# A change to a kernel

A Trainium2 kernel in raw Bass. Each change is traced through the code before it is run; then its result is given, and at the end why.

## The inputs

From the reference program:

~~~python
D_MODEL = 1024
BATCH = 1
SEQ = 128
DEPTH = 1
DEC_BATCH = 1
DEC_SEQ = 512
PAST_LEN = 128
GRID_W = 64
GLA_HEADS = 4
GLA_DK = D_MODEL // 16
GLA_DV = D_MODEL // 8
GLA_WIDTH = GLA_HEADS * GLA_DV
GATE_RANK = 16
GATE_NORM = 16.0
CHUNK = 64
POOL_WINDOWS = (2, 4, 8, 16)
POOL_GROUPS = 4
POOL_WIDTH = D_MODEL // 2
POOL_GC = POOL_WIDTH // POOL_GROUPS
MIX_WIDTH = GLA_WIDTH + POOL_WIDTH
N_EXPERTS = 16
CAPACITY_FACTOR = 2
D_FF_EXPERT = ((8 * D_MODEL // 3 + 127) // 128) * 128
SPLITS = (GLA_HEADS * GLA_DK, GLA_HEADS * GLA_DK, GLA_WIDTH, GLA_WIDTH, GATE_RANK, GATE_RANK, POOL_WIDTH)
IN_COLS = sum(SPLITS)
EPS = 1e-6
kernel_name = "hybrid_gla_pool_ecmoe_diffusion_step"
_drawn_inputs = setup_inputs
def setup_inputs(seed: int = 0) -> dict:
    key = jax.random.key(seed)
    ks = jax.random.split(key, 24)
    f32 = jnp.float32
    D = D_MODEL
    nrm = lambda k, shape, s: jax.random.normal(k, shape, f32) * s
    st_shape = (DEC_BATCH, DEPTH, GLA_HEADS, GLA_DK, GLA_DV)
    return {
        "x_prompt": nrm(ks[0], (BATCH, SEQ, D), 1.0),
        "x_sample": nrm(ks[1], (DEC_BATCH, DEC_SEQ, D), 1.0),
        "state_gla_fwd": nrm(ks[2], st_shape, 1.0),
        "state_gla_bwd": nrm(ks[3], st_shape, 1.0),
        "c": nrm(ks[4], (DEC_BATCH, D), 1.0),
        "c_ctx": nrm(ks[5], (D,), 1.0),
        "norm_mix_g": 1.0 + nrm(ks[6], (DEPTH, D), 0.02),
        "w_ada": nrm(ks[7], (DEPTH, D, 6 * D), 0.5 * D ** -0.5),
        "b_ada": nrm(ks[8], (DEPTH, 6 * D), 0.02),
        "w_in": nrm(ks[9], (DEPTH, D, IN_COLS), D ** -0.5),
        "w_a_up_f": nrm(ks[10], (DEPTH, GATE_RANK, GLA_HEADS * GLA_DK), GATE_RANK ** -0.5),
        "b_a_f": nrm(ks[11], (DEPTH, GLA_HEADS * GLA_DK), 0.1),
        "w_a_up_b": nrm(ks[12], (DEPTH, GATE_RANK, GLA_HEADS * GLA_DK), GATE_RANK ** -0.5),
        "b_a_b": nrm(ks[13], (DEPTH, GLA_HEADS * GLA_DK), 0.1),
        "gla_norm_g": 1.0 + nrm(ks[14], (DEPTH, GLA_DV), 0.02),
        "w_pool": nrm(ks[15], (DEPTH, POOL_GROUPS, POOL_GC, POOL_GC), POOL_GC ** -0.5),
        "pool_scale": 1.0 + nrm(ks[16], (DEPTH, POOL_WIDTH), 0.1),
        "w_out": nrm(ks[17], (DEPTH, MIX_WIDTH, D), MIX_WIDTH ** -0.5),
        "norm_ffn_g": 1.0 + nrm(ks[18], (DEPTH, D), 0.02),
        "w_router": nrm(ks[19], (DEPTH, D, N_EXPERTS), D ** -0.5),
        "w_e_gate": nrm(ks[20], (DEPTH, N_EXPERTS, D, D_FF_EXPERT), D ** -0.5),
        "w_e_up": nrm(ks[21], (DEPTH, N_EXPERTS, D, D_FF_EXPERT), D ** -0.5),
        "w_e_down": nrm(ks[22], (DEPTH, N_EXPERTS, D_FF_EXPERT, D), D_FF_EXPERT ** -0.5),
        "final_norm_g": 1.0 + nrm(ks[23], (D,), 0.02),
    }
def setup_inputs(seed=0):
    import zlib
    import numpy as np
    out = dict(_drawn_inputs(seed))
    spreads = {}
    factors = {'state_gla_fwd': 8.0,
     'state_gla_bwd': 8.0,
     'gla_norm_g': 8.0,
     'norm_ffn_g': 8.0,
     'final_norm_g': 2.905}
    for name, (base, spread) in spreads.items():
        noise = np.random.default_rng([zlib.crc32(name.encode()), seed]).standard_normal(out[name].shape)
        drawn = base * np.exp(spread * noise) if base else spread * noise
        out[name] = __import__('jax').numpy.asarray(drawn.astype(out[name].dtype))
    for name, factor in factors.items():
        out[name] = (out[name] * factor).astype(out[name].dtype)
    return out
~~~

## The kernel

This version passes the check below. Parts that the changes do not touch are left out, as marked.

~~~python
from contextlib import ExitStack
import concourse.bass as bass
from concourse import mybir
F32 = mybir.dt.float32
F32R = mybir.dt.float32r
U32 = mybir.dt.uint32
ALU = mybir.AluOpType
ACT = mybir.ActivationFunctionType
AX_X = mybir.AxisListType.X
P = 128
D = 1024
KD = D // P
L_LAT, L_CTX = 512, 128
T_LAT = L_LAT // P
TILES = T_LAT + 1
NTOK = L_LAT + L_CTX
LAT, CTX = 0, 1
HEADS, DK, DV, CHUNK = 4, 64, 128, 64
# ... lines 19 to 22 left out
EXPERTS = 16
FF = 2816
CAP_LAT, CAP_CTX = 2 * L_LAT // EXPERTS, 2 * L_CTX // EXPERTS
SLOTS = CAP_LAT + CAP_CTX
EPS = 1e-6
UNIT = 2048
RING = 11
PRE_RING = 3
SPLIT = 3
# ... lines 32 to 39 left out
PRE = [("ada", b, kh) for b in range(ADA_FIRST) for kh in range(2)]
WIN_BLOCKS = (0, 512, 1568, 1024)
# ... lines 42 to 60 left out
K_ID, K_TRIF, K_TRIB, K_POOL, K_COLS = 0, 128, 256, 384, 384 + 8 * 128
# ... lines 62 to 76 left out
    before = [q for q in range(j - 1, j - 5, -1) if q >= 0 and split_slot(q) == split_slot(j)]
# ... lines 78 to 84 left out
def build(nc, x_prompt, x_sample, state_fwd, state_bwd, c, c_ctx, norm_mix_g, w_ada, b_ada, w_in,
# ... lines 86 to 89 left out
    with ctx:
        base = (nc.sbuf_base + 63) // 64 * 64
        KB = 1024
# ... lines 93 to 95 left out
        SPL = RAW + RING * UNIT * 4
        DR = SPL + 2 * SPLIT * UNIT * 4
        EX = DR + 40 * KB
        def at(name, shape, dt, offset):
            return nc.alloc_sbuf_tensor_at(name, shape, dt, offset=offset)
# ... lines 101 to 117 left out
        modT = keep("modT", [P, 48, 2])
        modP = keep("modP", [P, 4, 2])
        scaleA = keep("scaleA", [P, KD, 2])
        scaleF = keep("scaleF", [P, KD, 2])
        eps = keep("eps", [P, 1])
        ss = keep("ss", [P, 20])
        rstd = keep("rstd", [P, 20])
# ... lines 125 to 141 left out
        S = at("S", [P, 24, HP, DV], F32, ST)
# ... lines 143 to 152 left out
        attn = at("attn", [P, TILES, HEADS, P], F32, HT + 10 * KB)
        eb = at("eb", [P, 2, 4, P], F32, HT + 20 * KB)
        enb = at("enb", [P, 2, 4, P], F32, HT + 24 * KB)
        kint = at("kint", [P, 2, 4, P], F32, HT + 28 * KB)
        kstT = at("kstT", [P, 2, 4, P], F32, HT + 32 * KB)
        kst = at("kst", [P, 2, 4, P], F32, HT + 36 * KB)
        on = at("on", [P, TILES, HEADS, P], F32, HT + 20 * KB)
        pT = at("pT", [P, 4, NTOK], F32, HT + 30 * KB)
        ojunk = at("ojunk", [P, P], F32, DR)
        wtmp = at("wtmp", [P, 512], F32, EX + K_POOL * 4)
        junk2 = at("junk2", [P, D], F32, EX + K_COLS * 4)
        xn2 = at("xn2", [P, TILES, D], F32, HT)
        xT = at("xT", [P, KD, P], F32, HT + 20 * KB)
        w_hix = at("w_hix", [P, UNIT], F32R, HT + 24 * KB)
        w_lox = at("w_lox", [P, UNIT], F32R, HT + 32 * KB)
        wrtS = at("wrtS", [P, 2, KD, EXPERTS], F32, wza_at)
# ... lines 169 to 182 stand in the diff
        prT = at("prT", [EXPERTS, NTOK], F32, ST + 20 * KB)
        pr = at("pr", [P, TILES, EXPERTS], F32, tk)
        prm = at("prm", [P, TILES], F32, tk + 320)
        prs = at("prs", [P, TILES], F32, tk + 352)
        gv = at("gv", [EXPERTS, SLOTS], F32, tk + 384)
        gi = at("gi", [EXPERTS, SLOTS], U32, tk + 704)
        gif = at("gif", [EXPERTS, SLOTS], F32, tk + 1024)
        gateT = at("gateT", [SLOTS, EXPERTS], F32, tk + 1344)
        idxT = at("idxT", [SLOTS, EXPERTS], U32, tk + 1408)
# ... lines 192 to 194 left out
        brow = at("brow", [2, EXPERTS], F32, tk + 1568)
        acc_sb = at("acc_sb", [P, TILES, D], F32, HT)
        fin_g = at("fin_g", [P, D], F32, HT + 20 * KB)
        fjunk = at("fjunk", [P, D], F32, HT + 24 * KB)
        ident = const[:, K_ID:K_ID + P]
# ... lines 200 to 203 left out
        bank = [ctx.enter_context(nc.psum_tensor(f"bank{n}", [P, 512], F32)) for n in range(8)]
# ... lines 205 to 220 left out
        xs_dram = nc.dram_tensor("xs_dram", (NTOK, D), F32).ap()
        xn2_dram = nc.dram_tensor("xn2_dram", (NTOK, D), F32).ap()
        acc_dram = nc.dram_tensor("acc_dram", (NTOK, D), F32).ap()
        def sem(name):
            return ctx.enter_context(nc.semaphore(name))
        vec_in, const_in = map(sem, ("vec_in", "const_in"))
        x_in = [sem(f"x_in{t}") for t in range(TILES)]
        small_in, up_in, state_in, xs_out, x_back, fin_in = map(sem, ("small_in", "up_in", "state_in", "xs_out", "x_back", "fin_in"))
        raw_full = [sem(f"raw_full{n}") for n in range(RING)]
        acc_out, xn2_out, xg_in, scattered, fin_n, out_done = map(sem, (
            "acc_out", "xn2_out", "xg_in", "scattered", "fin_n", "out_done"))
        acc_back = [sem(f"acc_back{t}") for t in range(TILES)]
# ... lines 233 to 238 stand in the diff
        mod_row, mod_ps, mod_done, gate_ps, gate_sb, gatef_sb = map(sem, ("mod_row", "mod_ps", "mod_done", "gate_ps", "gate_sb", "gatef_sb"))
        xT_ps, hl_done, hc_done, h_hi, h_lo = map(sem, ("xT_ps", "hl_done", "hc_done", "h_hi", "h_lo"))
        wza_h, wza_l, za_ps, za_sb = map(sem, ("wza_h", "wza_l", "za_ps", "za_sb"))
        la_ps, la_abs, la_exp, la_min, la_ln, la_done = map(sem, ("la_ps", "la_abs", "la_exp", "la_min", "la_ln", "la_done"))
        win_ps, evac_act, evac_dve = map(sem, ("win_ps", "evac_act", "evac_dve"))
        g_s1, g_exp, g_kst, g_attn, g_kstT, g_mask, g_kcopy, g_kv, g_kvs = map(sem, (
            "g_s1", "g_exp", "g_kst", "g_attn", "g_kstT", "g_mask", "g_kcopy", "g_kv", "g_kvs"))
        scan_done, o_ps, o_sq, o_rt, o_n = map(sem, ("scan_done", "o_ps", "o_sq", "o_rt", "o_n"))
        p_ps, p_sb, m_ps, m_hi, m_lo = map(sem, ("p_ps", "p_sb", "m_ps", "m_hi", "m_lo"))
        wo_ps, wo_ev, x2_sq, x2_rt, x2_n = map(sem, ("wo_ps", "wo_ev", "x2_sq", "x2_rt", "x2_n"))
# ... lines 249 to 255 stand in the diff
            "silu_done", "hid_done", "hidT_ps", "hidT_h", "hidT_l", "y_done", "gate_set"))
        y_free = sem("y_free")
        f_sq, f_rt, f_done = map(sem, ("f_sq", "f_rt", "f_done"))
        def rows(ap):
            return ap.rearrange("(k p) n -> p k n", p=P)
        def pre_source(n):
            kind, b, kh = PRE[n]
            if kind == "ada":
                w, c0 = w_ada[0], b * 512
            elif kind == "win":
                w, c0 = w_in[0], WIN_BLOCKS[b]
            else:
                w, c0 = w_out[0], b * 512
            return rows(w[kh * 512:(kh + 1) * 512, c0:c0 + 512])
        def expert_source(e, first, kind, g, h):
# ... lines 271 to 293 left out
        def tile_rows(dram, s):
            lo, hi = (0, L_LAT) if s == LAT else (L_LAT, NTOK)
# ... lines 296 to 298 left out
        def _(sp):
            def load(dst, src, done):
                sp.dma_start(dst, src).then_inc(done, 16)
# ... lines 302 to 306 left out
            for n in range(NPRE):
# ... lines 308 to 312 left out
                if n == WOUT0:
                    sp.wait_ge(g_s1, TILES)
                    sp.dma_start(gate_f[:, :], b_ada[0:1, 5 * D:6 * D].broadcast_to([SLOTS, D])).then_inc(gate_bias, 16)
                if n == FRONT - 1:
                    load(wza[:, :, :], rows(w_in[0, :, 1536:1568]), small_in)
                    load(wpool[:, :, :], w_pool[0].rearrange("g c d -> c g d"), small_in)
                    load(wrt[:, :, :], rows(w_router[0]), small_in)
            def expert_load(u, j, e, first):
                kind, g, h = u
                parts, _ = unit_shape(kind, g)
                load(raw[:, raw_slot(j), :].rearrange("p (k n) -> p k n", k=parts),
                     expert_source(e, first, kind, g, h), raw_full[raw_slot(j)])
            def fill(j):
                n = j + LEAD
                if EXP_SLOTS[n % RING] < PRE_RING and n < RING:
                    sp.wait_ge(lo_done, pre_last(EXP_SLOTS[n]) + 1)
                elif n == PRE_RING:
                    sp.wait_ge(wo_ps, 2 * T_LAT)
# ... lines 331 to 337 stand in the diff
                    sp.wait_ge(acc_out, 16 * TILES)
                elif n == 6:
                    sp.wait_ge(xg_in, 16)
# ... lines 341 to 348 left out
            with sp.Fori(0, EXPERTS - 2) as i:
# ... lines 350 to 352 left out
            for j in range(len(LAST)):
                sp.wait_ge(lo_done, unit(j - RING, EXPERTS - 1) + 1)
                expert_load(LAST[j], j, EXPERTS - 1, 0)
            sp.wait_ge(lo_done, unit(len(LAST), EXPERTS - 1))
            sp.dma_start(fin_g[:, :], final_norm_g.unsqueeze(0).broadcast_to([P, D])).then_inc(fin_in, 16)
            sp.wait_ge(scattered, 16 * EXPERTS)
# ... lines 359 to 366 left out
        def _(pool):
# ... lines 368 to 372 left out
            nc.gpsimd.memset(eps[:, :], EPS).then_inc(cleared, 1)
# ... lines 374 to 387 left out
            pool.dma_start(tile_rows(xs_dram, LAT), x_all[:, 0:T_LAT, :]).then_inc(xs_out, 16)
# ... lines 389 to 404 left out
            pool.dma_start(x2[:, 0:T_LAT, :], tile_rows(xs_dram, LAT)).then_inc(x_back, 16)
            pool.dma_start(x2[:, T_LAT, :], x_prompt[0]).then_inc(x_back, 16)
            for t in range(TILES):
                tok = slice(t * P, (t + 1) * P)
                pool.wait_ge(wo_ev, 2 * t + 2)
                pool.dma_start(acc_dram[tok, :], x2[:, t, :]).then_inc(acc_out, 16)
# ... lines 411 to 420 stand in the diff
                    pool.wait_ge(xe_ps, 2 * i + 2)
                    pool.wait_ge(xg_in, 16 * i + 16)
                    nc.gpsimd.tensor_copy(idx_g[:, :], idxT[:, bass.ds(i + 1, 1)]).then_inc(pool_step, 1)
# ... lines 424 to 432 left out
                nc.gpsimd.indirect_dma_start(
                    out=acc_dram[:, :], out_offset=bass.IndirectOffsetOnAxis(ap=idx_s[:, 0:1], axis=0),
                    in_=yrow[:, :], in_offset=None,
                    compute_op=ALU.add).then_inc(scattered, 16)
# ... lines 437 to 444 left out
        def _(act):
# ... lines 446 to 455 left out
            def high(u):
# ... lines 457 to 459 left out
                hi = w_hi[:, u % SPLIT, :] if pre_split(u) < SPLIT else w_hix[:, :]
                nc.scalar.copy(hi, raw[:, pre_slot(u), :]).then_inc(hi_done, 1)
# ... lines 462 to 464 left out
            nc.scalar.copy(vecT[:, :], bank[7][:, 0:V_ROWS]).then_inc(vecT_sb, 1)
# ... lines 466 to 468 left out
            nc.scalar.copy(cond[:, :, 0:2], silu_c[:, :].rearrange("p (s k) -> p k s", s=2)).then_inc(cond_hi, 1)
            def square(t):
# ... lines 471 to 473 left out
                nc.scalar.activation(rstd[:, t:t + 1], ss[:, t:t + 1], ACT.Sqrt, bias=eps[:, :], scale=1.0 / D).then_inc(x_rt, 1)
            def turned(t):
# ... lines 476 to 478 left out
                nc.scalar.copy(hT[:, 0:4, t * P:(t + 1) * P], bank[2 * (t % 2)][:, :].rearrange("p (k n) -> p k n", k=4)).then_inc(xT_act, 1)
            def mod_rows(b):
# ... lines 481 to 483 left out
                nc.scalar.copy(modrow[:, b % 2, :], ada_bank(b)[0:4, :]).then_inc(mod_row, 1)
# ... lines 485 to 507 left out
            nc.scalar.copy(wza_hi[:, :, 0:2 * RANK], wza[:, :, :]).then_inc(wza_h, 1)
            mod_rows(3)
            for k in range(KD):
                act.wait_ge(hl_done, k + 1)
                act.wait_ge(hc_done, k + 1)
                nc.scalar.copy(hT_hi[:, k, :], hT[:, k, :]).then_inc(h_hi, 1)
# ... lines 514 to 545 left out
            for t in range(TILES):
# ... lines 547 to 551 left out
                nc.scalar.copy(kst[:, t % 2], bank[6][:, :].rearrange("p (c t) -> p c t", c=4)).then_inc(g_kcopy, 1)
# ... lines 553 to 557 left out
                for ch in range(2):
                    act.wait_ge(g_kv, 2 * t + ch + 1)
                    kv = bank[7 - ch][:, :].rearrange("p (a h v) -> p a h v", a=2, h=HP)
                    for direction in range(2):
                        slot = state_slot(t, ch, direction, False)
                        nc.scalar.copy(S[:, slot], kv[:, direction]).then_inc(g_kvs, 1)
                high(ADA0 + 4 + 2 * t)
            for t in range(TILES):
                act.wait_ge(p_ps, t + 1)
                nc.scalar.copy(pT[:, :, t * P:(t + 1) * P], bank[5 + t % 2][:, :].rearrange("p (g t) -> p g t", g=4)).then_inc(p_sb, 1)
# ... lines 568 to 576 left out
            nc.scalar.activation(rstd[:, :], ss[:, :], ACT.Sqrt, bias=eps[:, :], scale=1.0 / DV).then_inc(o_rt, 1)
            for q in range(4):
                act.wait_ge(gate_ps, q + 1)
                nc.scalar.copy(gate_a[:, q // 2, q % 2 * 512:q % 2 * 512 + 512], bank[5 + q % 2][:, :]).then_inc(gate_sb, 1)
# ... lines 581 to 591 left out
            def square_row(t):
# ... lines 593 to 595 left out
                nc.scalar.activation(rstd[:, t:t + 1], ss[:, t:t + 1], ACT.Sqrt, bias=eps[:, :], scale=1.0 / D).then_inc(x2_rt, 1)
            def turned_row(t, q):
# ... lines 598 to 600 left out
                nc.scalar.copy(xT[:, 4 * q:4 * q + 4, :], bank[4 + q][:, :].rearrange("p (k n) -> p k n", k=4)).then_inc(xt_act, 1)
# ... lines 602 to 605 left out
            for t in range(1, T_LAT):
                turned_row(t - 1, 0)
                square_row(t)
            for t in range(T_LAT - 1):
# ... lines 610 to 615 stand in the diff
            turned_row(T_LAT, 0)
            turned_row(T_LAT, 1)
            exps(T_LAT)
            for h in range(2):
                act.wait_ge(grow_ps, h + 1)
                nc.scalar.copy(gate_row[:, h, :], bank[2 + h][0:2, :]).then_inc(grow_sb, 1)
            def high_of(j, i):
                act.wait_ge(raw_full[raw_slot(j)], raw_need(j, i))
                act.wait_ge(unit_used, unit(slot_free(j), i) + 1)
                nc.scalar.copy(hi_slot(j), raw[:, raw_slot(j), :]).then_inc(hi_done, 1)
            def high_first(j):
                act.wait_ge(raw_full[raw_slot(j)], raw_need(j, 0))
                if j < -1:
                    act.wait_ge(unit_used, [u for u in range(NPRE) if pre_split(u) == split_slot(j)][-1] + 1)
                else:
                    act.wait_ge(grow_ps, 2)
# ... lines 632 to 638 stand in the diff
                nc.scalar.activation(sg[:, g % 2, 0:w], bank[g % 2][0:SLOTS, 0:w], ACT.Silu).then_inc(silu_done, 1)
# ... lines 640 to 646 stand in the diff
                        hidden_high(j // 6, i)
                    if j in (7, 13, 19, 25):
                        silu(j // 6, j - 4, i)
                    if j == 27:
                        hidden_high(4, i)
                    if j == 28:
                        if not last:
                            act.wait_ge(unit_used, unit(25, i) + 1)
                            rows_high(i + 1)
# ... lines 656 to 658 left out
                    if j == 34:
                        silu(0, 31, i)
                    high_of(j, i)
                if last:
# ... lines 663 to 669 stand in the diff
            high_of(2, 0)
            with act.Fori(0, EXPERTS - 1) as i:
                expert(i, False)
            expert(EXPERTS - 1, True)
            act.wait_ge(fin_in, 16)
            for t in range(TILES):
# ... lines 676 to 678 left out
                nc.scalar.activation(rstd[:, t:t + 1], ss[:, t:t + 1], ACT.Sqrt, bias=eps[:, :], scale=1.0 / D).then_inc(f_rt, 1)
        @block.vector
        def _(dve):
# ... lines 682 to 691 left out
            def low(u):
                dve.wait_ge(hi_done, u + 1)
                hi, lo = (w_hi[:, u % SPLIT, :], w_lo[:, u % SPLIT, :]) if pre_split(u) < SPLIT else (w_hix[:, :], w_lox[:, :])
                nc.vector.tensor_tensor(lo, raw[:, pre_slot(u), :], hi, ALU.subtract).then_inc(lo_done, 1)
            def place(t):
                dve.wait_ge(x_in[t], 32)
                nc.vector.tensor_tensor(x_all[:, t, :], x_all[:, t, :], pos_sb[:, t, :], ALU.add).then_inc(x_pos, 1)
            def norm(t):
                dve.wait_ge(x_rt, t + 1)
                step(nc.vector.reciprocal(rstd[:, t:t + 1], rstd[:, t:t + 1]))
                nc.vector.tensor_scalar(xn[:, t, :], x_all[:, t, :], rstd[:, t:t + 1], None, ALU.mult).then_inc(x_norm, 1)
# ... lines 703 to 706 left out
            def mod_columns(b):
# ... lines 708 to 713 left out
                nc.vector.tensor_tensor(modT[:, 4 * b:4 * b + 4, :], modP[:, :, :], q[:, :, 2:4], ALU.add).then_inc(mod_done, 1)
            dve.wait_ge(cond_hi, 1)
            nc.vector.tensor_tensor(cond[:, :, 2:4], silu_c[:, :].rearrange("p (s k) -> p k s", s=2), cond[:, :, 0:2], ALU.subtract).then_inc(cond_lo, 1)
# ... lines 717 to 745 left out
            nc.vector.scalar_tensor_tensor(out=scaleA[:, :, :], in0=modT[:, 8:16, :], scalar=1.0, in1=gm, op0=ALU.add, op1=ALU.mult).then_inc(mod_done, 1)
# ... lines 747 to 749 left out
            def modulated(k):
                for s, lo, hi, done in ((LAT, 0, L_LAT, hl_done), (CTX, L_LAT, NTOK, hc_done)):
                    nc.vector.tensor_scalar(hT[:, k, lo:hi], hT[:, k, lo:hi], scaleA[:, k, s:s + 1],
                                            modT[:, k, s:s + 1], ALU.mult, ALU.add).then_inc(done, 1)
            modulated(0)
            dve.wait_ge(wza_h, 1)
            nc.vector.tensor_tensor(wza_lo[:, :, 0:2 * RANK], wza[:, :, :], wza_hi[:, :, 0:2 * RANK], ALU.subtract).then_inc(wza_l, 1)
            for k in range(KD):
# ... lines 758 to 760 left out
                nc.vector.tensor_tensor(hT_lo[:, k, :], hT[:, k, :], hT_hi[:, k, :], ALU.subtract).then_inc(h_lo, 1)
                if k in (3, 6):
                    low(8 + k // 3)
            for b in range(4):
# ... lines 765 to 776 left out
                if b == 1:
                    for t in range(TILES):
                        dve.wait_ge(la_ln, t + 1)
                        dve.wait_ge(la_min, t + 1)
                        nc.vector.tensor_tensor(la[:, t, :], la[:, t, :], lt[:, t, :], ALU.subtract).then_inc(la_done, 1)
# ... lines 782 to 866 left out
            for t in range(TILES):
# ... lines 868 to 871 left out
                nc.vector.tensor_tensor(on[:, t], on[:, t], proj[:, t, 3, :].rearrange("p (h v) -> p h v", h=HEADS), ALU.mult).then_inc(o_n, 1)
            for m in range(2 * HEADS):
# ... lines 874 to 876 left out
                nc.vector.scalar_tensor_tensor(out=mix[:, 0:T_LAT, 1, m, :], in0=mix_bank(m).rearrange("p (t n) -> p t n", t=T_LAT),
                                               scalar=scale, in1=mix[:, 0:T_LAT, 0, m, :], op0=ALU.mult, op1=ALU.subtract).then_inc(m_lo, 1)
                if h == HEADS - 1:
                    dve.wait_ge(m_hi, m + 1 + HEADS + (4 if m >= HEADS else 0))
                    for q in range(HEADS):
                        col = vecT[:, V_GGLA:V_GGLA + 1] if m < HEADS else vecT[:, V_PSC + q:V_PSC + q + 1]
                        nc.vector.scalar_tensor_tensor(out=mix[:, T_LAT, 1, m - 3 + q, :], in0=mix_ctx(m - 3 + q),
                                                       scalar=col, in1=mix[:, T_LAT, 0, m - 3 + q, :], op0=ALU.mult, op1=ALU.subtract).then_inc(m_lo, 1)
            dve.wait_ge(mod_done, ADA_SPLIT + 1)
            gf = vecT[:, V_GFFN:V_GFFN + KD].unsqueeze(2).broadcast_to([P, KD, 2])
            nc.vector.scalar_tensor_tensor(out=scaleF[:, :, :], in0=modT[:, 32:40, :], scalar=1.0, in1=gf, op0=ALU.add, op1=ALU.mult).then_inc(mod_done, 1)
            dve.wait_ge(mod_done, ADA_SPLIT + 2)
            for st in (LAT, CTX):
                nc.vector.tensor_tensor(wrtS[:, st], wrt[:, :, :], scaleF[:, :, st].unsqueeze(2).broadcast_to([P, KD, EXPERTS]), ALU.mult).then_inc(wrt_set, 1)
            low(WOUT0 + 3)
            dve.wait_ge(brow_ps, 1)
            nc.vector.tensor_copy(brow[:, :], bank[6][0:2, 0:EXPERTS]).then_inc(brow_set, 1)
            dve.wait_ge(gate_sb, 4)
            dve.wait_ge(x_back, 32)
            def residual(t, half):
                cols = slice(half * 512, half * 512 + 512)
                if t < T_LAT:
                    dve.wait_ge(wo_ps, 2 * t + half + 1)
                else:
                    dve.wait_ge(unit_used, WOUT0 + 2 * half + 2)
                step(nc.vector.tensor_tensor(wtmp[:, :], bank[2 * (t % 2) + half][:, :], gate_a[:, CTX if t == T_LAT else LAT, cols], ALU.mult))
                nc.vector.tensor_tensor(x2[:, t, cols], x2[:, t, cols], wtmp[:, :], ALU.add).then_inc(wo_ev, 1)
                dve.wait_ge(wo_ev, 2 * t + half + 1)
            def norm2(t):
                dve.wait_ge(x2_rt, t + 1)
                step(nc.vector.reciprocal(rstd[:, t:t + 1], rstd[:, t:t + 1]))
                nc.vector.tensor_scalar(xn2[:, t, :], x2[:, t, :], rstd[:, t:t + 1], None, ALU.mult).then_inc(x2_n, 1)
# ... lines 909 to 913 left out
            def less_max(t):
# ... lines 915 to 917 left out
                nc.vector.tensor_scalar(pr[:, t, :], lg, prm[:, t:t + 1], None, ALU.subtract).then_inc(r_sub, 1)
            def share(t):
                dve.wait_ge(r_exp, t + 1)
                step(nc.vector.reciprocal(prs[:, t:t + 1], prs[:, t:t + 1]))
                nc.vector.tensor_scalar(pr[:, t, :], pr[:, t, :], prs[:, t:t + 1], None, ALU.mult).then_inc(r_pr, 1)
# ... lines 923 to 941 left out
            less_max(T_LAT - 1)
            share(T_LAT - 1)
            dve.wait_ge(r_prT, 1)
# ... lines 945 to 953 stand in the diff
                    less_max(T_LAT)
                if r == 6:
                    share(T_LAT)
            dve.wait_ge(r_prT, 2)
            step(nc.vector.tensor_copy(prT[:, L_LAT:NTOK], bank[7][0:EXPERTS, P:2 * P]))
            for r in range(CAP_CTX // 8):
                best(L_LAT, CAP_LAT + 8 * r, r == CAP_CTX // 8 - 1)
            step(nc.vector.tensor_copy(gif[:, :], gi[:, :]))
# ... lines 962 to 968 stand in the diff
                nc.vector.tensor_tensor(lo_slot(j), raw[:, raw_slot(j), :], hi_slot(j), ALU.subtract).then_inc(lo_done, 1)
            def modulate(i, q):
                dve.wait_ge(xe_ps, 2 * i + q + 1)
                ps = bank[5][:, 0:4 * SLOTS].rearrange("p (k s) -> p k s", k=4)
                for s, lo, hi in ((LAT, 0, CAP_LAT), (CTX, CAP_LAT, SLOTS)):
                    nc.vector.tensor_tensor(xem[:, 4 * q:4 * q + 4, lo:hi], ps[:, :, lo:hi],
                                            scaleF[:, 4 * q:4 * q + 4, s].unsqueeze(2).broadcast_to([P, 4, hi - lo]), ALU.mult).then_inc(xe_mul, 1)
                if q == 0:
                    return
                dve.wait_ge(xe_mul, 4 * i + 4)
                for s, lo, hi in ((LAT, 0, CAP_LAT), (CTX, CAP_LAT, SLOTS)):
                    nc.vector.tensor_tensor(xem[:, :, lo:hi], xem[:, :, lo:hi],
# ... lines 981 to 987 stand in the diff
                nc.vector.tensor_tensor(hid[:, g % 2, 0:w], sg[:, g % 2, 0:w], bank[6 + g % 2][0:SLOTS, 0:w], ALU.mult).then_inc(hid_done, 1)
# ... lines 989 to 996 stand in the diff
                dve.wait_ge(y_free, i + 1)
                for half in range(2):
                    cols = slice(half * 512, half * 512 + 512)
                    nc.vector.scalar_tensor_tensor(out=yrow[:, cols], in0=bank[2 + half][0:SLOTS, :], scalar=gate_cur[:, :],
                                                   in1=gate_f[:, cols], op0=ALU.mult, op1=ALU.mult).then_inc(y_done, 1)
                dve.wait_ge(y_done, 2 * i + 4)
            def expert(i, last):
                nc.vector.tensor_copy(gate_cur[:, :], gateT[:, bass.ds(i, 1)]).then_inc(gate_set, 1)
                for j in range(3, len(LAST) if last else EXP_UNITS + 3):
# ... lines 1006 to 1009 left out
                    if j in (18, 24) and not last:
                        modulate(i + 1, j // 24)
                    if j == 27:
                        hidden_low(4, i)
                    if j == 28:
                        if not last:
                            rows_low(i + 1)
# ... lines 1017 to 1023 left out
                    low_of(j, i)
                if last:
                    hidden_low(5, i)
                    weigh(i, True)
# ... lines 1028 to 1043 stand in the diff
            low_of(2, 0)
            with dve.Fori(0, EXPERTS - 1) as i:
                expert(i, False)
            expert(EXPERTS - 1, True)
            dve.wait_ge(fin_in, 16)
            for t in range(TILES):
                dve.wait_ge(f_rt, t + 1)
                step(nc.vector.reciprocal(rstd[:, t:t + 1], rstd[:, t:t + 1]))
                nc.vector.scalar_tensor_tensor(out=acc_sb[:, t, :], in0=acc_sb[:, t, :], scalar=rstd[:, t:t + 1], in1=fin_g[:, :],
                                               op0=ALU.mult, op1=ALU.mult).then_inc(f_done, 1)
        @block.tensor
        def _(pe):
            def product(out, xh, xl, wh, wl, first, last):
                nc.tensor.matmul(out, xh, wh, start=first, stop=False)
                nc.tensor.matmul(out, xh, wl, start=False, stop=False)
# ... lines 1059 to 1069 left out
            nc.tensor.transpose(bank[7][:, 0:V_ROWS], vecs[:, :], ident[0:V_ROWS, 0:V_ROWS]).then_inc(vecT_ps, 1)
            pe.wait_ge(cond_hi, 1)
            pe.wait_ge(cond_lo, 1)
            def ada(b):
# ... lines 1074 to 1079 left out
                for kh in range(2):
                    split_ready(u0 + kh)
                    wh, wl = parts(u0 + kh, 4)
# ... lines 1083 to 1133 left out
            for kh in range(2):
                split_ready(WIN0 + kh)
                wh, wl = parts(WIN0 + kh, 4)
# ... lines 1137 to 1148 left out
            for b in range(1, 4):
                for kh in range(2):
                    u = WIN0 + 2 * b + kh
                    split_ready(u)
                    wh, wl = parts(u, 4)
# ... lines 1154 to 1231 left out
            for t in range(TILES):
                for h in range(HEADS):
                    hp, r = h // 2, slice(h % 2 * DK, h % 2 * DK + DK)
                    cols = slice(h * DV, (h + 1) * DV)
# ... lines 1236 to 1274 left out
            def mixed(t, half, kh, ks):
                u = WOUT0 + 2 * half + kh
                if t == 0:
                    split_ready(u)
                if t >= 2 and kh == 0 and ks[0] == 0:
                    pe.wait_ge(wo_ev, 2 * (t - 2) + half + 1)
                wh, wl = parts(u, 4)
                for k in ks:
                    kk = 4 * kh + k
                    last = product(bank[2 * (t % 2) + half][:, :], mix[:, t, 0, kk, :], mix[:, t, 1, kk, :], wh[:, k, :], wl[:, k, :], kk == 0, kk == KD - 1)
                if ks[-1] == 3:
                    if t == TILES - 1:
                        last.then_inc(unit_used, 1)
                    elif kh == 1:
                        last.then_inc(wo_ps, 1)
            def turn_row(t):
                pe.wait_ge(x2_n, t + 1)
                for q in range(2):
                    if t >= 1:
                        if q == 0:
                            pe.wait_ge(xt_act, t)
                        else:
                            pe.wait_ge(xt_dve, t)
                    for k in range(4):
                        last = nc.tensor.transpose(bank[4 + q][:, k * P:(k + 1) * P], xn2[:, t, (4 * q + k) * P:(4 * q + k + 1) * P], ident)
                    last.then_inc(xt_ps, 1)
            def logits(t):
                st = CTX if t == T_LAT else LAT
                if t == 0:
                    pe.wait_ge(wrt_set, 2)
                    pe.wait_ge(brow_set, 1)
                if t < T_LAT:
                    pe.wait_ge(xt_act, t + 1)
                    pe.wait_ge(xt_dve, t + 1)
                else:
                    pe.wait_ge(xt_act, t + 2)
                out = bank[7][:, t * EXPERTS:(t + 1) * EXPERTS]
# ... lines 1312 to 1327 stand in the diff
                mixed(t, 0, 0, every)
                mixed(t, 0, 1, every)
                if t >= 1:
                    turn_row(t - 1)
                mixed(t, 1, 0, every)
                mixed(t, 1, 1, every)
# ... lines 1334 to 1365 stand in the diff
                else:
                    pe.wait_ge(xe_mul, 4 * i + 2)
                for k in range(4):
                    last = nc.tensor.transpose(bank[5][:, k * SLOTS:(k + 1) * SLOTS], xg[:, (4 * q + k) * P:(4 * q + k + 1) * P],
                                               ident[0:SLOTS, 0:SLOTS])
                last.then_inc(xe_ps, 1)
            def slot_parts(j, k):
                return [w.rearrange("p (k n) -> p k n", k=k) for w in (hi_slot(j), lo_slot(j))]
# ... lines 1374 to 1380 stand in the diff
                    kk = n_k * h + k
                    nc.tensor.matmul(out, xe_hi[:, kk, :], wh[:, k, :], start=kk == 0, stop=False)
                    nc.tensor.matmul(out, xe_lo[:, kk, :], wh[:, k, :], start=False, stop=False)
                pe.wait_ge(lo_done, unit(j, i) + 1)
                for k in range(n_k):
                    last = nc.tensor.matmul(out, xe_hi[:, n_k * h + k, :], wl[:, k, :], start=False, stop=h == n_u - 1 and k == n_k - 1)
                last.then_inc(unit_used, 1)
            def turn_hidden(g, i):
                pe.wait_ge(hid_done, i * GROUPS + g + 1)
                for q in range(unit_shape("up", g)[1] // P):
                    last = nc.tensor.transpose(bank[4][:, q * SLOTS:(q + 1) * SLOTS], hid[:, g % 2, q * P:(q + 1) * P],
                                               ident[0:SLOTS, 0:SLOTS])
                last.then_inc(hidT_ps, 1)
            def down(g, h, j, i):
                wh, wl = slot_parts(j, 2)
                if h == 0:
                    pe.wait_ge(hidT_l, i * GROUPS + g + 1)
                if g == 0 and h == 0:
                    pe.wait_ge(y_done, 2 * i + 2)
                pe.wait_ge(hi_done, unit(j, i) + 1)
# ... lines 1401 to 1413 stand in the diff
                for j, (kind, g, h) in enumerate(LAST if last else BODY):
                    if kind == "down":
                        if last and g == GROUPS - 1:
# ... lines 1417 to 1419 left out
                    if kind == "next_gate" and h == 0:
                        pe.wait_ge(xe_l, i + 2)
                    into(kind.removeprefix("next_"), g, h, j, i)
# ... lines 1423 to 1426 left out
                    if j == 29:
                        turn_hidden(5, i)
                    if j in (14, 20) and not last:
# ... lines 1430 to 1437 stand in the diff
            expert(EXPERTS - 1, True)
_INS = ["x_prompt", "x_sample", "state_gla_fwd", "state_gla_bwd", "c", "c_ctx", "norm_mix_g", "w_ada", "b_ada", "w_in",
        "w_a_up_f", "b_a_f", "w_a_up_b", "b_a_b", "gla_norm_g", "w_pool", "pool_scale", "w_out", "norm_ffn_g",
        "w_router", "w_e_gate", "w_e_up", "w_e_down", "final_norm_g"]
_OUTS = [(1, L_CTX, D), (1, L_LAT, D), (1, 1, HEADS, DK, DV), (1, 1, HEADS, DK, DV)]
def shape_constants():
# ... lines 1444 to 1450 left out
    for g, w in enumerate(POOLS):
        for s, seg in ((LAT, GRID_W), (CTX, L_CTX)):
            start = i // seg * seg
            lo = np.maximum(i - w // 2, start)
            hi = np.minimum(i - w // 2 + w - 1, start + seg - 1)
# ... lines 1456 to 1480 left out
~~~

## The check

Each version is built for the chip and then run in the instruction-level simulator with its race detector on. The run must end, and the outputs must be finite and agree with the reference within bounds. A version can fail by a data race, a semaphore race, a deadlock, NaN or inf, wrong values, a read of memory that it has not written, or a refusal by the build. The simulator fills memory that was never written with NaN and refuses most reads of bytes that still belong to an earlier tile.

## Change 1, to the kernel above

~~~diff
--- before.py
+++ after.py
@@ -169,14 +169,14 @@
         ada_raw = at("ada_raw", [P, 4, UNIT], F32, DR)
         gate_row = at("gate_row", [2, 2, 512], F32, modrow_at)
         xg = at("xg", [SLOTS, D], F32, EX + K_COLS * 4)
-        xem = at("xem", [P, KD, SLOTS], F32, DR + 32 * KB)
-        xe_hi = at("xe_hi", [P, KD, SLOTS], F32R, DR + 32 * KB + 2560)
-        xe_lo = at("xe_lo", [P, KD, SLOTS], F32R, DR + 32 * KB + 5120)
+        xem = at("xem", [P, KD, SLOTS], F32, DR + 28 * KB)
+        xe_hi = at("xe_hi", [P, KD, P], F32R, DR + 32 * KB)
+        xe_lo = at("xe_lo", [P, KD, P], F32R, DR + 36 * KB)
         sg = at("sg", [SLOTS, 2, GROUP], F32, DR)
         hid = at("hid", [SLOTS, 2, GROUP], F32, DR + 4 * KB)
-        hT2_hi = at("hT2_hi", [P, 2, 4, SLOTS], F32R, DR + 8 * KB)
-        hT2_lo = at("hT2_lo", [P, 2, 4, SLOTS], F32R, DR + 8 * KB + 2560)
-        yrow = at("yrow", [SLOTS, D], F32, DR + 14 * KB)
+        hT2_hi = at("hT2_hi", [P, 2, 4, P], F32R, DR + 8 * KB)
+        hT2_lo = at("hT2_lo", [P, 2, 4, P], F32R, DR + 12 * KB)
+        yrow = at("yrow", [SLOTS, D], F32, DR + 16 * KB)
         w_hi3 = at("w_hi3", [P, UNIT], F32R, DR + 20 * KB)
         w_lo3 = at("w_lo3", [P, UNIT], F32R, late)
         tk = EX + K_COLS * 4 + 4 * KB
@@ -233,6 +233,7 @@
         hi_done, lo_done, unit_used = map(sem, ("hi_done", "lo_done", "unit_used"))
         act_step, dve_step, pool_step = map(sem, ("act_step", "dve_step", "pool_step"))
         cleared, pool_turn = sem("cleared"), sem("pool_turn")
+        padded = sem("padded")
         vecT_ps, vecT_sb, cond_hi, cond_lo = map(sem, ("vecT_ps", "vecT_sb", "cond_hi", "cond_lo"))
         x_pos, x_sq, x_rt, x_norm = map(sem, ("x_pos", "x_sq", "x_rt", "x_norm"))
         xT_act, xT_dve = map(sem, ("xT_act", "xT_dve"))
@@ -249,7 +250,9 @@
         xt_ps, xt_act, xt_dve, lg_ps, wrt_set, brow_ps, brow_set = map(sem, (
             "xt_ps", "xt_act", "xt_dve", "lg_ps", "wrt_set", "brow_ps", "brow_set"))
         r_sub, r_exp, r_pr, r_prT = map(sem, ("r_sub", "r_exp", "r_pr", "r_prT"))
-        ada_in, gate_bias, grow_ps, grow_sb, x2_rc = map(sem, ("ada_in", "gate_bias", "grow_ps", "grow_sb", "x2_rc"))
+        ada_in = [sem(f"ada_in{q}") for q in range(4)]
+        gate_bias, grow_ps, grow_sb, x2_rc = map(sem, ("gate_bias", "grow_ps", "grow_sb", "x2_rc"))
+        x0_mod, x0_h, x0_l, primed = map(sem, ("x0_mod", "x0_h", "x0_l", "primed"))
         topk, idx_ps, idx_sb = map(sem, ("topk", "idx_ps", "idx_sb"))
         xe_ps, xe_mul, xe_mod, xe_h, xe_l = map(sem, ("xe_ps", "xe_mul", "xe_mod", "xe_h", "xe_l"))
         silu_done, hid_done, hidT_ps, hidT_h, hidT_l, y_done, gate_set = map(sem, (
@@ -331,7 +334,7 @@
                     for q in range(4):
                         b, kh = divmod(q, 2)
                         c0 = (ADA_SPLIT + b) * 512
-                        load(ada_raw[:, q, :].rearrange("p (k n) -> p k n", k=4), rows(w_ada[0, kh * 512:(kh + 1) * 512, c0:c0 + 512]), ada_in)
+                        load(ada_raw[:, q, :].rearrange("p (k n) -> p k n", k=4), rows(w_ada[0, kh * 512:(kh + 1) * 512, c0:c0 + 512]), ada_in[q])
                     sp.wait_ge(unit_used, NPRE)
                 elif n == 5:
                     sp.wait_ge(x2_n, TILES)
@@ -411,10 +414,16 @@
                 pool.wait_ge(x2_n, t + 1)
                 pool.dma_start(xn2_dram[tok, :], xn2[:, t, :]).then_inc(xn2_out, 16)
             pool.wait_ge(xn2_out, 16 * TILES)
-            pool.wait_ge(idx_sb, 2)
+            pool.wait_ge(idx_sb, 1)
             nc.gpsimd.indirect_dma_start(
                 out=xg[:, :], out_offset=None, in_=xn2_dram[:, :],
                 in_offset=bass.IndirectOffsetOnAxis(ap=idxT[:, 0:1], axis=0)).then_inc(xg_in, 16)
+            pool.wait_ge(grow_ps, 2)
+            for t in (xe_hi, xe_lo):
+                nc.gpsimd.memset(t[:, :, SLOTS:P].bitcast(F32), 0.0).then_inc(padded, 1)
+            for t in (hT2_hi, hT2_lo):
+                for g in range(2):
+                    nc.gpsimd.memset(t[:, g, :, SLOTS:P].bitcast(F32), 0.0).then_inc(padded, 1)
             steps0 = n[0]
             def rows_of(i, last):
                 if not last:
@@ -610,6 +619,7 @@
                 exps(t)
             turned_row(T_LAT - 1, 0)
             exps(T_LAT - 1)
+            nc.scalar.activation(rstd[:, TILES:TILES + 1], eps[:, :], ACT.Sqrt).then_inc(primed, 1)
             square_row(T_LAT)
             act.wait_ge(x2_rc, 1)
             nc.scalar.activation(xn2[:, T_LAT, :], x2[:, T_LAT, :], ACT.Copy, scale=rstd[:, T_LAT:TILES]).then_inc(x2_n, 1)
@@ -632,7 +642,7 @@
                 nc.scalar.copy(hi_slot(j), raw[:, raw_slot(j), :]).then_inc(hi_done, 1)
             def rows_high(i):
                 act.wait_ge(xe_mod, 2 * i + 2)
-                nc.scalar.copy(xe_hi[:, :, :], xem[:, :, :]).then_inc(xe_h, 1)
+                nc.scalar.copy(xe_hi[:, :, 0:SLOTS], xem[:, :, :]).then_inc(xe_h, 1)
             def silu(g, done, i):
                 w = unit_shape("up", g)[1]
                 act.wait_ge(unit_used, unit(done, i) + 1)
@@ -640,7 +650,7 @@
             def hidden_high(g, i):
                 n_k = unit_shape("up", g)[1] // P
                 act.wait_ge(hidT_ps, i * GROUPS + g + 1)
-                nc.scalar.copy(hT2_hi[:, g % 2, 0:n_k], bank[4][:, 0:n_k * SLOTS].rearrange("p (c s) -> p c s", c=n_k)).then_inc(hidT_h, 1)
+                nc.scalar.copy(hT2_hi[:, g % 2, 0:n_k, 0:SLOTS], bank[4][:, 0:n_k * SLOTS].rearrange("p (c s) -> p c s", c=n_k)).then_inc(hidT_h, 1)
             def expert(i, last):
                 for j in range(3, len(LAST) if last else EXP_UNITS + 3):
                     if j in (5, 11, 17, 23):
@@ -663,7 +673,10 @@
                     hidden_high(5, i)
             for j in range(-LEAD, 0):
                 high_first(j)
-            rows_high(0)
+            act.wait_ge(x0_mod, 2)
+            nc.scalar.copy(xe_hi[:, 0:4, 0:SLOTS], xem[:, 0:4, :]).then_inc(x0_h, 1)
+            act.wait_ge(xe_mod, 2)
+            nc.scalar.copy(xe_hi[:, 4:8, 0:SLOTS], xem[:, 4:8, :]).then_inc(xe_h, 1)
             high_of(0, 0)
             high_of(1, 0)
             silu(0, -1, 0)
@@ -945,9 +958,9 @@
             step(nc.vector.tensor_copy(prT[:, 0:L_LAT], bank[6][0:EXPERTS, :]))
             for r in range(CAP_LAT // 8):
                 best(0, 8 * r, r == CAP_LAT // 8 - 1)
-                if r == 0:
+                if r == 1:
                     residual(T_LAT, 1)
-                if r == 1:
+                if r == 2:
                     dve.wait_ge(x2_rt, TILES)
                     nc.vector.reciprocal(rstd[:, T_LAT:TILES], rstd[:, T_LAT:TILES]).then_inc(x2_rc, 1)
                 if r == 5:
@@ -962,7 +975,8 @@
             nc.vector.tensor_scalar(gif[:, CAP_LAT:SLOTS], gif[:, CAP_LAT:SLOTS], float(L_LAT), None, ALU.add).then_inc(topk, 1)
             dve.wait_ge(idx_ps, 1)
             nc.vector.tensor_copy(idxT[:, :], bank[1][0:SLOTS, EXPERTS:2 * EXPERTS]).then_inc(idx_sb, 1)
-            nc.vector.tensor_copy(gateT[:, :], bank[1][0:SLOTS, 0:EXPERTS]).then_inc(idx_sb, 1)
+            dve.wait_ge(idx_ps, 2)
+            nc.vector.tensor_copy(gateT[:, :], bank[0][0:SLOTS, 0:EXPERTS]).then_inc(idx_sb, 1)
             dve.wait_ge(idx_sb, 2)
             def low_of(j, i):
                 dve.wait_ge(hi_done, unit(j, i) + 1)
@@ -981,7 +995,7 @@
                                             modT[:, 24:32, s].unsqueeze(2).broadcast_to([P, KD, hi - lo]), ALU.add).then_inc(xe_mod, 1)
             def rows_low(i):
                 dve.wait_ge(xe_h, i + 1)
-                nc.vector.tensor_tensor(xe_lo[:, :, :], xem[:, :, :], xe_hi[:, :, :], ALU.subtract).then_inc(xe_l, 1)
+                nc.vector.tensor_tensor(xe_lo[:, :, 0:SLOTS], xem[:, :, :], xe_hi[:, :, 0:SLOTS], ALU.subtract).then_inc(xe_l, 1)
             def hidden(g, i):
                 w = unit_shape("up", g)[1]
                 dve.wait_ge(silu_done, i * GROUPS + g + 1)
@@ -989,8 +1003,8 @@
             def hidden_low(g, i):
                 n_k = unit_shape("up", g)[1] // P
                 dve.wait_ge(hidT_h, i * GROUPS + g + 1)
-                nc.vector.tensor_tensor(hT2_lo[:, g % 2, 0:n_k], bank[4][:, 0:n_k * SLOTS].rearrange("p (c s) -> p c s", c=n_k),
-                                        hT2_hi[:, g % 2, 0:n_k], ALU.subtract).then_inc(hidT_l, 1)
+                nc.vector.tensor_tensor(hT2_lo[:, g % 2, 0:n_k, 0:SLOTS], bank[4][:, 0:n_k * SLOTS].rearrange("p (c s) -> p c s", c=n_k),
+                                        hT2_hi[:, g % 2, 0:n_k, 0:SLOTS], ALU.subtract).then_inc(hidT_l, 1)
             def weigh(i, last):
                 dve.wait_ge(unit_used, unit((len(LAST) if last else EXP_UNITS) - 1, i) + 1)
                 dve.wait_ge(gate_set, i + 1)
@@ -1028,16 +1042,29 @@
             dve.sem_inc(y_done, 2)
             for j in range(-LEAD, -1):
                 low_of(j, 0)
+            for q in range(2):
+                part_mod = x0_mod if q == 0 else xe_mod
+                dve.wait_ge(xe_ps, q + 1)
+                ps = bank[5][:, 0:4 * SLOTS].rearrange("p (k s) -> p k s", k=4)
+                ks = slice(4 * q, 4 * q + 4)
+                for s, lo, hi in ((LAT, 0, CAP_LAT), (CTX, CAP_LAT, SLOTS)):
+                    nc.vector.tensor_tensor(xem[:, ks, lo:hi], ps[:, :, lo:hi],
+                                            scaleF[:, ks, s].unsqueeze(2).broadcast_to([P, 4, hi - lo]), ALU.mult).then_inc(xe_mul, 1)
+                dve.wait_ge(xe_mul, 2 * q + 2)
+                for s, lo, hi in ((LAT, 0, CAP_LAT), (CTX, CAP_LAT, SLOTS)):
+                    nc.vector.tensor_tensor(xem[:, ks, lo:hi], xem[:, ks, lo:hi],
+                                            modT[:, 24 + 4 * q:28 + 4 * q, s].unsqueeze(2).broadcast_to([P, 4, hi - lo]), ALU.add).then_inc(part_mod, 1)
+            dve.wait_ge(x0_h, 1)
+            nc.vector.tensor_tensor(xe_lo[:, 0:4, 0:SLOTS], xem[:, 0:4, :], xe_hi[:, 0:4, 0:SLOTS], ALU.subtract).then_inc(x0_l, 1)
+            dve.wait_ge(xe_h, 1)
+            nc.vector.tensor_tensor(xe_lo[:, 4:8, 0:SLOTS], xem[:, 4:8, :], xe_hi[:, 4:8, 0:SLOTS], ALU.subtract).then_inc(xe_l, 1)
+            low_of(-1, 0)
             dve.wait_ge(gate_bias, 16)
             for half in range(2):
                 cols = slice(half * 512, half * 512 + 512)
                 dve.wait_ge(gate_ps, 5 + half)
                 nc.vector.tensor_tensor(gate_f[:, cols], gate_f[:, cols], bank[2 + half][0:SLOTS, :], ALU.add).then_inc(gatef_sb, 1)
             dve.wait_ge(gatef_sb, 2)
-            modulate(0, 0)
-            modulate(0, 1)
-            rows_low(0)
-            low_of(-1, 0)
             low_of(0, 0)
             low_of(1, 0)
             hidden(0, 0)
@@ -1312,16 +1339,16 @@
                 for k in range(KD):
                     nc.tensor.matmul(out, xT[:, k, :], wrtS[:, st, k, :], start=k == 0, stop=False)
                 nc.tensor.matmul(out, ident[0:2, st:st + 1].broadcast_to([2, P]), brow[:, :], start=False, stop=True).then_inc(lg_ps, 1)
-            def gate_rows(b, kh):
+            def gate_rows(b, kh, ks):
                 out = bank[2 + b][0:2, :]
-                pe.wait_ge(ada_in, 64)
-                if kh == 0:
+                pe.wait_ge(ada_in[2 * b + kh], 16)
+                if kh == 0 and ks[0] == 0:
                     pe.wait_ge(wo_ev, 2 * (T_LAT - 1) + b + 1)
                 w = ada_raw[:, 2 * b + kh, :].rearrange("p (k n) -> p k n", k=4)
                 x = silu_c[:, :].rearrange("p (s k) -> p k s", s=2)
-                for k in range(4):
+                for k in ks:
                     last = nc.tensor.matmul(out, x[:, 4 * kh + k, :], w[:, k, :], start=kh + k == 0, stop=kh + k == 4)
-                if kh == 1:
+                if kh == 1 and ks[-1] == 3:
                     last.then_inc(grow_ps, 1)
             every = range(4)
             for t in range(T_LAT):
@@ -1334,32 +1361,34 @@
                 if t >= 1:
                     logits(t - 1)
             mixed(T_LAT, 0, 0, every)
+            turn_row(T_LAT - 1)
             mixed(T_LAT, 0, 1, range(2))
-            turn_row(T_LAT - 1)
+            logits(T_LAT - 1)
             mixed(T_LAT, 0, 1, range(2, 4))
-            logits(T_LAT - 1)
-            mixed(T_LAT, 1, 0, every)
             pe.wait_ge(r_pr, T_LAT)
             for t in range(T_LAT):
                 last = nc.tensor.transpose(bank[6][0:EXPERTS, t * P:(t + 1) * P], pr[:, t, :], ident)
             last.then_inc(r_prT, 1)
+            mixed(T_LAT, 1, 0, every)
             mixed(T_LAT, 1, 1, every)
-            gate_rows(0, 0)
-            gate_rows(0, 1)
+            gate_rows(0, 0, every)
+            gate_rows(0, 1, range(2))
             turn_row(T_LAT)
-            gate_rows(1, 0)
+            gate_rows(0, 1, range(2, 4))
             logits(T_LAT)
-            gate_rows(1, 1)
+            gate_rows(1, 0, range(2))
             pe.wait_ge(r_pr, TILES)
             nc.tensor.transpose(bank[7][0:EXPERTS, P:2 * P], pr[:, T_LAT, :], ident).then_inc(r_prT, 1)
+            gate_rows(1, 0, range(2, 4))
+            gate_rows(1, 1, every)
+            pe.wait_ge(topk, 1)
+            nc.tensor.transpose(bank[1][0:SLOTS, EXPERTS:2 * EXPERTS], gif[:, :], ident[0:EXPERTS, 0:EXPERTS]).then_inc(idx_ps, 1)
+            nc.tensor.transpose(bank[0][0:SLOTS, 0:EXPERTS], gv[:, :], ident[0:EXPERTS, 0:EXPERTS]).then_inc(idx_ps, 1)
             for half in range(2):
                 pe.wait_ge(grow_sb, half + 1)
                 for st, lo, hi in ((LAT, 0, CAP_LAT), (CTX, CAP_LAT, SLOTS)):
                     last = nc.tensor.matmul(bank[2 + half][lo:hi, :], ident[0:2, st:st + 1].broadcast_to([2, hi - lo]), gate_row[:, half, :], start=True, stop=True)
                 last.then_inc(gate_ps, 1)
-            pe.wait_ge(topk, 1)
-            nc.tensor.transpose(bank[1][0:SLOTS, 0:EXPERTS], gv[:, :], ident[0:EXPERTS, 0:EXPERTS])
-            nc.tensor.transpose(bank[1][0:SLOTS, EXPERTS:2 * EXPERTS], gif[:, :], ident[0:EXPERTS, 0:EXPERTS]).then_inc(idx_ps, 1)
             def turn_rows(i, q):
                 if q == 0:
                     pe.wait_ge(xg_in, 16 * i + 16)
@@ -1374,7 +1403,7 @@
             def into(kind, g, h, j, i):
                 n_k, w = unit_shape(kind, g)
                 wh, wl = slot_parts(j, n_k)
-                out = bank[(0 if kind == "gate" else 6) + g % 2][0:SLOTS, 0:w]
+                out = bank[(0 if kind == "gate" else 6) + g % 2][:, 0:w]
                 n_u = KD // n_k
                 pe.wait_ge(hi_done, unit(j, i) + 1)
                 for k in range(n_k):
@@ -1401,13 +1430,13 @@
                 halves_ = [slice(half * 512, half * 512 + 512) for half in range(2)]
                 for q in range(2):
                     for half, cols in enumerate(halves_):
-                        out = bank[2 + half][0:SLOTS, :]
+                        out = bank[2 + half][:, :]
                         nc.tensor.matmul(out, hT2_hi[:, g % 2, 2 * h + q, :], wh[:, q, cols], start=g == 0 and h == 0 and q == 0, stop=False)
                         nc.tensor.matmul(out, hT2_lo[:, g % 2, 2 * h + q, :], wh[:, q, cols], start=False, stop=False)
                 pe.wait_ge(lo_done, unit(j, i) + 1)
                 for q in range(2):
                     for half, cols in enumerate(halves_):
-                        last = nc.tensor.matmul(bank[2 + half][0:SLOTS, :], hT2_hi[:, g % 2, 2 * h + q, :], wl[:, q, cols],
+                        last = nc.tensor.matmul(bank[2 + half][:, :], hT2_hi[:, g % 2, 2 * h + q, :], wl[:, q, cols],
                                                 start=False, stop=g == GROUPS - 1 and q == 1)
                 last.then_inc(unit_used, 1)
             def expert(i, last):
@@ -1430,8 +1459,11 @@
                         turn_rows(i + 1, j // 20)
             turn_rows(0, 0)
             turn_rows(0, 1)
-            pe.wait_ge(xe_l, 1)
+            pe.wait_ge(x0_l, 1)
+            pe.wait_ge(padded, 6)
             for j, (kind, g, h) in enumerate(FIRST):
+                if h == 1:
+                    pe.wait_ge(xe_l, 1)
                 into(kind.removeprefix("next_"), g, h, j - LEAD, 0)
             with pe.Fori(0, EXPERTS - 1) as i:
                 expert(i, False)
~~~

### Trace

1. Hunks in order.
- Layout: `xem` to DR+28K; `xe_hi`, `xe_lo`, `hT2_hi`, `hT2_lo` widened from 80 to 128 columns; `yrow` to DR+16K.
- Semaphores: `padded`, four `ada_in[q]`, `x0_mod`, `x0_h`, `x0_l`, `primed`.
- SP: each ada load signals its own semaphore.
- Pool: gather waits `idx_sb` 1; six memsets after `grow_ps` 2.
- Scalar: a priming Sqrt into `rstd[:, 5]`; copies limited to `0:SLOTS`; expert 0 rows in two halves.
- Vector: `residual(T_LAT, 1)` and the reciprocal one round later; `gateT` from bank 0; expert 0 modulation in halves; `gate_f` adds moved later.
- Tensor: `gate_rows` takes `ks`; tail reordered; `gv` transposed into bank 0; outputs of `into` and `down` on 128 partitions; FIRST waits `x0_l`, `padded`, then `xe_l` at h == 1.

2. Bytes, with SLOTS = 64 + 16 = 80. `sg` DR+0..4K, `hid` 4..8K. `hT2_hi` is 2*4*128*4 = 4096, so 8..12K; `hT2_lo` 12..16K; `yrow` 16..20K; `w_hi3` 20..28K; `xem` 8*80*4 = 2560, so 28..30.5K; `xe_hi` 8*128*4 = 4096, so 32..36K; `xe_lo` 36..40K. EX begins at DR+40K. No two expert buffers among them overlap.

3. `ada_raw` covers DR+0..32K, so `xem` now lies over its q = 3 and `hT2` over q = 1. Can they be written while `gate_rows` still reads? The memsets follow `pool.wait_ge(grow_ps, 2)`, whose second increment is on the last matmul of `gate_rows(1, 1, every)`. `xem` is first written after `dve.wait_ge(xe_ps, q + 1)`, and `turn_rows` follows all gate rows on the tensor queue. The Trainium skill's TensorE page says matmuls complete in program order. Closed. Any reads of mixer operands by `mixed(T_LAT, ...)` also precede `grow_ps` 2 there, so the 32..40K memsets are ordered behind those.

4. Padding count: `xe_hi`, `xe_lo` give 2; `hT2_hi`, `hT2_lo` with g = 0, 1 give 4; total 6 = `pe.wait_ge(padded, 6)`. Memsets touch columns 80..127, engine copies 0..79: disjoint. They are SBUF writes, legal for GpSimd. `bitcast(F32)` keeps the element size. Every later 128-column stationary read follows that wait on the same queue, so columns 80..127 hold zero and partitions 80..127 of the outputs are never read (`[0:SLOTS, ...]` in silu, hidden, weigh).

5. `ada_in`: each semaphore gets 16 once; `gate_rows(b, kh)` waits `ada_in[2 * b + kh]`, the same q it reads. Calls: (0,0) all, (0,1) 0..1, (0,1) 2..3, (1,0) 0..1, (1,0) 2..3, (1,1) all. `start` only at kh + k == 0; `stop` only at kh = 1, k = 3. `grow_ps` fires on `kh == 1 and ks[-1] == 3`: twice. Transposes between them use banks 4, 5 and 7, so no start flag clears banks 2 or 3. The guard `wo_ev` 7 + b precedes the first write of bank 2 + b.

6. Tail order: can the tensor queue block on something that it issues later? `turn_row(3)` waits `x2_n` 4, `xt_act` 3, `xt_dve` 3. `logits(3)` waits `xt_act` 4 and `xt_dve` 4, and now comes before `mixed(T_LAT, 0, 1, range(2, 4))`, which gives the `unit_used` of `residual(T_LAT, 0)`. A cycle would arise if the vector queue ran that residual before its copy of tile 3. The vector lines just before `less_max(T_LAT - 1)` are left out; no printed line shows such an order, so this stays an open risk and not a finding.

7. `pe.wait_ge(r_pr, T_LAT)` now precedes half 1 of the context tile. Vector runs `less_max(3)`, `share(3)` before it, and `residual(T_LAT, 1)` sits at r == 1, after `r_prT` 1. No cycle. Then scalar `square_row(T_LAT)`, vector reciprocal at r == 2, `x2_rc`, `xn2` copy, `turn_row(T_LAT)`, `logits(T_LAT)`, `less_max(T_LAT)` in a later round: each step waits only on earlier ones.

8. Bank 7: `logits(3)` was moved, but its waits are unchanged, so its order against vector reads rests on the same semaphores. `logits(T_LAT)` follows the `r_pr` 4 wait, past the earlier reads. The bank 7 transpose follows `r_pr` 5.

9. The priming Sqrt writes column 5 of `rstd` ([P, 20]). The live statistic is column 4 (`T_LAT:TILES`), so nothing live is overwritten. `primed` has no waiter, which blocks nobody.

10. Indices: `gif` goes to bank 1, `idx_ps` 1; `gv` to bank 0, `idx_ps` 2. Does vector read bank 1 while the tensor engine writes the same bank? No, the second transpose is in bank 0, and the next writes are banks 2 and 3. `gateT` is read after `idx_ps` 2. The PSUM page makes the bank and quadrant the unit of collision; these differ in bank. Context residuals, readers of banks 0 and 1, precede `topk` on vector. The gather needs only `idxT`, whose copy makes the first `idx_sb` increment; ScalarE and VectorE are strict FIFO.

11. Bank 0 again: the first `into` overwrites it on 128 partitions. It waits `x0_l` 1, which vector gives after its `gateT` copy and `dve.wait_ge(idx_sb, 2)`. Closed.

12. Expert 0 counts. `xe_mul`: q = 0 gives 2, q = 1 gives 4; `turn_rows(0, 1)` waits 2, so bank 5 is released after both reads. `x0_mod` 2 comes from q = 0, `xe_mod` 2 from q = 1. For expert 1, `modulate` waits 8 and `rows_high(1)` waits `xe_mod` 4: still met. `xe_h` and `xe_l` each reach 1, then 2, matching `i + 1` and `i + 2`. Slices `24 + 4 * q:28 + 4 * q` give 24..27 and 28..31, the old 24:32.

13. Read-after-write on vector: the adds wait `xe_mul` 2q + 2; the subtractions follow `x0_h` and `xe_h`, which scalar gives after `x0_mod` 2 and `xe_mod` 2. In FIRST, h = 0 of a 4 x 512 unit reads kk 0..3, covered by `x0_l`; h = 1 reads 4..7 after `xe_l` 1.

14. Moved blocks: `low_of(-1, 0)` follows `xe_l`, and the unit -1 matmuls wait `lo_done` only then. Scalar supplies `hi_done` for it in `high_first` before `x0_mod`. The `gate_f` adds read banks 2 and 3 after `sem_inc(y_done, 2)`; could `down` overwrite first? `down` waits `hidT_l` 1, which vector gives after `hidden(0, 0)`, after `gatef_sb` 2. Closed. `gate_ps` 5 and 6 need `grow_sb`, supplied by scalar before `high_first`.

15. Eight semaphores are added to a list visibly below the 256 on the core, of which some are reserved. Matmul outputs are at most 512 columns on 128 partitions, one bank each.

16. No printed line yields a fault. The riskiest new access is `xem` and the zero fills over `ada_raw`, closed by `pool.wait_ge(grow_ps, 2)` and the `xe_ps` wait. The residual risk is a deadlock at `logits(3)` if the unseen vector lines place the context residual early. The forecast is a pass.

Verdict before the run: it passes the check (chance of passing: 77 in 100).

### Result

The version passed the check. It also gave the right result on a Trainium2 chip.

## Why change 1 passed

A near version failed with a data race:

~~~text
PsumBankConflict: PSUM bank conflict (core 0): DVE READ(bank1) and the earlier PE WRITE(bank1) both use PSUM bank 1, partitions 0-31, and nothing orders them: the earlier instruction is PE instruction #1474 and engine DVE is only synchronized with PE instructions through #1473.
Prior Instruction I-4277 :  PE Matmult out=[dt.float32@bank1_set:[[512, 80], [1, 16]]] in=[dt.float32@const_52_set:[[1408, 16], [1, 16]], dt.float32@gv_122_set:[[80, 16], [1, 80]]] start_tensor_calc=True stop_tensor_calc=True is_transpose=True tile_size=(32, 128) tile_position=(0, 0)  update:S[idx_ps]++1
[cut]
~~~

From that version to this one:

~~~diff
--- before.py
+++ after.py
@@ -977,5 +977,5 @@
             nc.vector.tensor_copy(idxT[:, :], bank[1][0:SLOTS, EXPERTS:2 * EXPERTS]).then_inc(idx_sb, 1)
             dve.wait_ge(idx_ps, 2)
-            nc.vector.tensor_copy(gateT[:, :], bank[1][0:SLOTS, 0:EXPERTS]).then_inc(idx_sb, 1)
+            nc.vector.tensor_copy(gateT[:, :], bank[0][0:SLOTS, 0:EXPERTS]).then_inc(idx_sb, 1)
             dve.wait_ge(idx_sb, 2)
             def low_of(j, i):
@@ -1384,5 +1384,5 @@
             pe.wait_ge(topk, 1)
             nc.tensor.transpose(bank[1][0:SLOTS, EXPERTS:2 * EXPERTS], gif[:, :], ident[0:EXPERTS, 0:EXPERTS]).then_inc(idx_ps, 1)
-            nc.tensor.transpose(bank[1][0:SLOTS, 0:EXPERTS], gv[:, :], ident[0:EXPERTS, 0:EXPERTS]).then_inc(idx_ps, 1)
+            nc.tensor.transpose(bank[0][0:SLOTS, 0:EXPERTS], gv[:, :], ident[0:EXPERTS, 0:EXPERTS]).then_inc(idx_ps, 1)
             for half in range(2):
                 pe.wait_ge(grow_sb, half + 1)
~~~

The place most easily broken is the index handover. `idx_ps` now rises twice: after the `gif` transpose into `bank[1]`, then after the `gv` transpose. The vector copy of `idxT` waits only for the first and reads `bank[1][0:SLOTS, EXPERTS:2 * EXPERTS]`, so the second transpose can be running during that read.

The deciding line sends `gv` to `bank[0][0:SLOTS, 0:EXPERTS]`. The `gateT` copy reads it there after `dve.wait_ge(idx_ps, 2)`.

In the near version the second transpose wrote `bank[1][0:SLOTS, 0:EXPERTS]`: other columns, same bank. The message names that write by its input `gv_122_set` and output `bank1_set` (PE #1474), and says that DVE was synchronized only through #1473. That fits a read released by the `gif` transpose, so the DVE read is very likely the `idxT` copy; the printed part does not name it. Before the change the `gv` transpose came first and the sole increment sat on the `gif` transpose behind it, so one wait covered both.

The rule is stated by the message and by the Trainium skill's PSUM page: two engines' accesses are kept apart by bank and 32-partition quadrant, not by address. Bank 0 is free: the context residual's read precedes `topk` on vector, and the first `into` waits for `x0_l`, given after the `gateT` copy.

The trace in hindsight. The forecast was right. Step 10 decided it: it asked whether vector reads bank 1 while the tensor engine writes it, and closed that with the second transpose being in bank 0. Step 11 closed the reuse of bank 0 by the first `into`. 

Step 6 left open a deadlock at `logits(T_LAT - 1)` because the vector lines before `less_max(T_LAT - 1)` are left out; the simulator pass and the chip run settle that no hang occurs. Step 13 took a 4 x 512 unit, though `unit_shape` is not printed.

To carry over. When one completion increment covering two PSUM transposes is split so that a reader can start after the first, check that the second does not write the reader's bank and quadrants, even at other columns.
